# A change to a kernel

A Trainium2 kernel in Tile. Each change is traced through the code before it is run; then its result is given, and at the end why.

## The inputs

From the reference program:

~~~python
D_MODEL = 2048
BATCH = 1
SEQ = 256
DEPTH = 1
MIX_WIDTH = D_MODEL
DIFF_WIDTH = MIX_WIDTH // 2
MLA_WIDTH = MIX_WIDTH - DIFF_WIDTH
DIFF_HEAD_DIM = 64
DIFF_V_DIM = 2 * DIFF_HEAD_DIM
DIFF_HEADS = DIFF_WIDTH // DIFF_V_DIM
DIFF_ROT_DIM = DIFF_HEAD_DIM // 4
ROPE_THETA = 500000.0
LAMBDA_INIT_STD = 0.1
MLA_V_DIM = 128
MLA_HEADS = MLA_WIDTH // MLA_V_DIM
MLA_NOPE_DIM = 128
MLA_ROPE_DIM = 64
MLA_ROPE_THETA = 10000.0
Q_LORA_RANK = D_MODEL // 4
KV_LORA_RANK = D_MODEL // 8
D_FF = 4 * D_MODEL
Q_BLOCK = 128
NORM_EPS = 1e-6
N_MOD = 6
DIFF_Q_COLS = DIFF_HEADS * 2 * DIFF_HEAD_DIM
DIFF_K_COLS = DIFF_HEADS * 2 * DIFF_HEAD_DIM
DIFF_V_COLS = DIFF_HEADS * DIFF_V_DIM
IN_COLS = DIFF_Q_COLS + DIFF_K_COLS + DIFF_V_COLS + Q_LORA_RANK + KV_LORA_RANK + MLA_ROPE_DIM
HEAD_DIM = 128
MOBA_HEADS = 8
MOBA_BLOCK = 256
MOBA_TOPK = 3
DSA_HEADS = 8
IDX_HEADS = 16
IDX_DIM = 64
DSA_TOPK_MAX = 256
D_FF_2 = 4 * D_MODEL
ROPE_THETA_2 = 10000.0
Q_CHUNK = 32
RMS_EPS = 1e-6
def setup_inputs(seed=0):
    out = dict(first_inputs(seed))
    for name, value in second_inputs(seed + 1).items():
        if name != "x":
            out[name + "_2"] = value
    return out
def setup_inputs(seed=0):
    import zlib
    import numpy as np
    out = dict(_drawn_inputs(seed))
    spreads = {}
    factors = {'g_norm_mix': 5.476,
     'lambda_q1': 3.966,
     'lambda_k1': 5.527,
     'lambda_q2': 8.0,
     'lambda_k2': 8.0,
     'g_diff_sub': 4.765,
     'g_q_a': 8.0,
     'g_kv_a': 6.742,
     'g_norm_ffn': 2.827,
     'g_pre_mix_2': 2.905,
     'g_post_mix_2': 16.339,
     'g_pre_ffn_2': 49.662,
     'g_post_ffn_2': 89.151}
    for name, (base, spread) in spreads.items():
        noise = np.random.default_rng([zlib.crc32(name.encode()), seed]).standard_normal(out[name].shape)
        drawn = base * np.exp(spread * noise) if base else spread * noise
        out[name] = __import__('jax').numpy.asarray(drawn.astype(out[name].dtype))
    for name, factor in factors.items():
        out[name] = (out[name] * factor).astype(out[name].dtype)
    return out
~~~

## The kernel

This version passes the check below. Parts that the changes do not touch are left out, as marked.

~~~python
from collections import deque
from contextlib import ExitStack
import numpy as np
import concourse.bass as bass
import concourse.tile as tile
from concourse import mybir
from concourse._compat import with_exitstack
F32 = mybir.dt.float32
F32R = mybir.dt.float32r
I32 = mybir.dt.int32
AF = mybir.ActivationFunctionType
ALU = mybir.AluOpType
AX = mybir.AxisListType
P = 128
D = 2048
T = 256
FF = 8192
CW = 512
EPS = 1e-6
NEG = -1.0e30
# ... lines 21 to 30 stand in the diff
    pieces, where, at = [], {}, 0
    def put(name, v):
        nonlocal at
        v = np.ascontiguousarray(v.reshape(P, -1).astype(f))
        where[name] = (at, v.shape[1])
        at += v.shape[1]
        pieces.append(v)
# ... lines 38 to 55 left out
    return np.concatenate(pieces, axis=1), where
CONST, CONST_AT = _constants()
class Task:
    def __init__(self, gen):
        self.gen = gen
        self.done = False
# ... lines 62 to 66 left out
class Background:
    def __init__(self):
        self.near, self.far = deque(), deque()
# ... lines 70 to 79 left out
    def add_near(self, gen):
        t = Task(gen)
        self.near.append(t)
        return t
# ... lines 84 to 94 left out
def tile_two_blocks(ctx: ExitStack, tc: tile.TileContext, a, const_in, out):
    nc = tc.nc
    consts = ctx.enter_context(tc.tile_pool(name="consts", bufs=1))
    sb = ctx.enter_context(tc.tile_pool(name="sb", bufs=1))
    psum = ctx.enter_context(tc.tile_pool(name="psum", bufs=1, space=bass.MemoryType.PSUM))
    ctx.enter_context(tc.manual_schedule())
    bg = Background()
    def big(name, shape, dt=F32):
        return sb.tile([P] + shape, dt, name=name, tag="big", bufs=N_BIG)
    def small(name, shape, dt=F32):
        return sb.tile([P] + shape, dt, name=name, tag="small", bufs=N_SMALL)
    def tiny(name, n, dt=F32):
        return sb.tile([P, n], dt, name=name, tag="tiny", bufs=24)
    def ps_mm(name):
        return psum.tile([P, CW], F32, name=name, tag="ps", bufs=8)
    def ps_sc(name):
        return psum.tile([P, CW], F32, name=name, tag="ps", bufs=8)
    def ps_tr(name):
        return psum.tile([P, CW], F32, name=name, tag="ps", bufs=8)
# ... lines 114 to 119 left out
    first = CONST_AT["mask"][0]
    c_rows = small("c_rows", [P])[:32]
    for i, n in enumerate(("c", "c_2")):
        nc.sync.dma_start(c_rows[16 * i:16 * i + 16], a[n][0].rearrange("(k p) -> k p", p=P))
    nc.scalar.dma_start(cst[:, :first], const_in[:, :first])
    VECS = ["g_norm_mix", "g_norm_ffn", "g_pre_mix_2", "g_pre_ffn_2", "g_q_a", "g_kv_a", "g_diff_sub"]
    v_rows = small("v_rows", [P])
    v_at, at = {}, 0
    for n in VECS:
        k = a[n].shape[1] // P
        nc.gpsimd.dma_start(v_rows[at:at + k], a[n][0].rearrange("(k p) -> k p", p=P))
        v_at[n] = at
        at += k
    n_v = at
    b_rows = small("b_rows", [P])
    for blk, n in enumerate(("b_ada", "b_ada_2")):
        for half, sec in enumerate((0, 3)):
            r = 64 * blk + 32 * half
            nc.gpsimd.dma_start(b_rows[r:r + 32],
                                a[n][0][sec * D:(sec + 2) * D].rearrange("(k p) -> k p", p=P))
    b_gate = consts.tile([16, CW], F32, name="b_gate")
    for blk, n in enumerate(("b_ada", "b_ada_2")):
        for m in range(2):
            r = 8 * blk + 4 * m
            nc.gpsimd.dma_start(b_gate[r:r + 4], a[n][0][(3 * m + 2) * D:(3 * m + 3) * D]
                                .rearrange("(j c) -> j c", c=CW))
    ones = consts.tile([P, P], F32, name="ones")
    nc.vector.memset(ones, 1.0)
    pt = ps_tr("c_t")
    nc.tensor.transpose(pt[:, :32], c_rows, ident[:32, :32])
    c_col = consts.tile([P, 32], F32, name="c_col")
    nc.vector.tensor_copy(c_col, pt[:, :32])
    c_exp = consts.tile([P, 32], F32, name="c_exp")
    nc.scalar.activation(c_exp, c_col, AF.Exp, scale=-1.0)
    nc.vector.tensor_scalar(c_exp, c_exp, 1.0, None, op0=ALU.add)
    nc.vector.reciprocal(c_exp, c_exp)
    s_col = consts.tile([P, 2, 16], F32, name="s_col")
    nc.vector.tensor_mul(s_col.rearrange("p a k -> p (a k)"), c_col, c_exp)
    x = [big(f"x{t}", [D]) for t in range(2)]
    v_col = consts.tile([P, n_v], F32, name="v_col")
    b_col = consts.tile([P, P], F32, name="b_col")
    lam = consts.tile([P, 1], F32, name="lam")
    g_sub = consts.tile([P, 1], F32, name="g_sub")
    rope_d = consts.tile([P, 2, 3, 8], F32, name="rope_d")
    rope_m = consts.tile([P, 2, 3, 32], F32, name="rope_m")
    cols = {(b, m, w): consts.tile([P, 16], F32, name=f"col{b}{m}{w}")
            for b in range(2) for m in range(2) for w in ("shift", "gain")}
    pos_i = consts.tile([2, P], I32, name="pos_i")
    nc.gpsimd.dma_start(pos_i, a["positions"][0].rearrange("(t p) -> t p", p=P))
    lam_in = small("lam_in", [4, 64])
    for i, n in enumerate(("lambda_q1", "lambda_k1", "lambda_q2", "lambda_k2")):
        nc.gpsimd.dma_start(lam_in[:, i], bass.AP(tensor=a[n].tensor, offset=a[n].offset, ap=[[0, P], [1, 64]]))
    nc.gpsimd.dma_start(cst[:, first:], const_in[:, first:])
# ... lines 173 to 179 left out
    def columns():
        p1 = ps_tr("v_t")
        nc.tensor.transpose(p1[:, :n_v], v_rows[:n_v], ident[:n_v, :n_v])
        nc.vector.tensor_copy(v_col, p1[:, :n_v])
        p2 = ps_tr("b_t")
        nc.tensor.transpose(p2[:, :P], b_rows, ident)
# ... lines 186 to 191 stand in the diff
        nc.vector.tensor_mul(pr, l4[:, :, 0], l4[:, :, 1])
        ls = tiny("lam_s", 2)
        nc.vector.reduce_sum(ls, pr, axis=AX.X)
# ... lines 195 to 197 left out
        nc.vector.tensor_scalar(lam, lam, LAMBDA_INIT, None, op0=ALU.add)
# ... lines 199 to 204 left out
        ang = small("ang", [2, 40])
        o_d, o_m = CONST_AT["inv_d"][0], CONST_AT["inv_m"][0]
        assert o_m == o_d + 8
        for t in range(2):
            nc.vector.tensor_scalar(ang[:, t], cst[:, o_d:o_d + 40], pos[:, t:t + 1], None, op0=ALU.mult)
        turns = small("turns", [2, 40])
        magic = 12582912.0
        nc.vector.tensor_scalar(turns, ang, 0.15915494309189535, magic, op0=ALU.mult, op1=ALU.add)
        nc.vector.tensor_scalar(turns, turns, -magic, None, op0=ALU.add)
# ... lines 214 to 216 left out
        for c in (c1, c2, c3):
            nc.vector.scalar_tensor_tensor(ang, turns, -c, ang, op0=ALU.mult, op1=ALU.add)
# ... lines 219 to 222 left out
        nc.scalar.activation(hs, ang, AF.Sin, scale=0.5)
# ... lines 224 to 232 left out
    setup_columns = (nothing, columns)
    setup_tables = (nothing, set_tables)
# ... lines 235 to 255 left out
        for _ in range(3):
# ... lines 257 to 265 left out
    def finished(gen):
        while True:
            try:
                next(gen)
            except StopIteration as e:
                return e.value
    def in_turn(*gens):
        gens = list(gens)
        while gens:
            for g in list(gens):
                try:
                    next(g)
                except StopIteration:
                    gens.remove(g)
# ... lines 280 to 308 left out
    class Acts:
        def __init__(self, name, nk):
            self.name, self.tiles = name, [None] * (-(-nk // 4))
# ... lines 312 to 321 left out
        def need(self, k, t):
            pass
    class NormActs(Acts):
        def __init__(self, name, src, rstd, gain, shift, before=None):
            super().__init__(name, 16)
            self.src, self.rstd, self.gain, self.shift, self.before = src, rstd, gain, shift, before
            self.done = [0, 0]
            self.r = {}
            self.scaled = {}
        def prepare(self, t):
            if t not in self.r:
                self.r[t] = None
                self.r[t] = yield from self.rstd(t)
                self.scale(0, t)
                yield
        def scale(self, j, t):
# ... lines 338 to 363 left out
        def need(self, k, t):
            if self.before is not None:
                self.upto(k // 4, t)
                return
            self.upto(k // 4, t, *([self.prepare(1)] if k == 0 and t == 0 else []))
            if t == 1:
                for u in range(2):
                    self.upto((k + 2) // 4, u)
    class Group:
        def __init__(self, name, w, row, nk, col, n, acts, post=None, pre=None, mode="B", post_t=None,
                     head=False, tail=False):
            self.name, self.w, self.row, self.nk, self.col, self.n = name, w, row, nk, col, n
            self.acts, self.post, self.pre, self.mode, self.post_t = acts, post, pre, mode, post_t
            self.head, self.tail = head, tail
# ... lines 378 to 415 left out
    class Piece:
        def __init__(self, g, k0, nk):
            self.g, self.k0, self.nk = g, k0, nk
            r = g.row + k0 * P
            self.src = g.w[r:r + nk * P, g.col:g.col + g.n].rearrange("(k p) c -> p k c", p=P)
            self.n = g.n
            self.slot = "split"
        def process(self):
            if self.slot == "big":
                both = big("w0", [2, self.nk, self.n], F32R)
                self.hi, self.lo = both[:, 0], both[:, 1]
            else:
                self.hi = sb.tile([P, self.nk, self.n], F32R, name="wh", tag="wh", bufs=N_SPLIT)
                self.lo = sb.tile([P, self.nk, self.n], F32R, name="wl", tag="wl", bufs=N_SPLIT)
            nc.scalar.activation(self.hi, self.raw, AF.Copy)
            nc.vector.tensor_sub(self.lo, self.raw, self.hi)
            del self.raw
    def consume(pieces):
        g = pieces[0].g
        if pieces[0].k0 == 0 and not g.head:
            g.begin()
        last = pieces[-1].k0 + pieces[-1].nk == g.nk
        if len(pieces) == 1:
            p = pieces[0]
            for i in range(p.nk):
                g.mm(p.k0 + i, p.hi[:, i], p.lo[:, i], (0, 1))
                bg.step()
            if last and g.post_t is not None:
                g.post_t(g.ps[0], 0)
                g.post_t(g.ps[1], 1)
        else:
            for t in range(2):
                for p in pieces:
                    for i in range(p.nk):
                        g.mm(p.k0 + i, p.hi[:, i], p.lo[:, i], (t,))
                        if i % 2:
                            bg.step()
                if last and g.post_t is not None:
                    g.post_t(g.ps[t], t)
        for p in pieces:
            del p.hi, p.lo
        if last:
            if g.post is not None:
                g.post(g.ps)
            g.ps = None
    def wait_steps(n=3):
        for _ in range(n):
            yield
    def row_chunk(name, v, j):
        g = small(name, [CW])
        nc.gpsimd.dma_start(g, bass.AP(tensor=v.tensor, offset=v.offset + j * CW, ap=[[0, P], [1, CW]]))
        return g
    class Modulation:
        def __init__(self, blk, sec, j):
            self.blk, self.sec, self.j = blk, sec, j
            self.w = a["w_ada" if blk == 0 else "w_ada_2"][0]
# ... lines 472 to 477 stand in the diff
            if self.kind == "gate" and self.blk == 1:
                self.gpost = row_chunk("gpost", a["g_post_mix_2" if self.sec == 2 else "g_post_ffn_2"], self.j)
        def finish(self):
            blk, m, j, acc = self.blk, self.sec // 3, self.j, self.acc
            if self.kind == "gate":
                i = 8 * blk + 4 * m + j
                nc.vector.scalar_tensor_tensor(acc[0:16], b_gate, ident[0:16, i:i + 1], acc[0:16],
                                               op0=ALU.mult, op1=ALU.add)
                yield from wait_steps()
                ps = ps_tr("gate_ps")
                nc.tensor.matmul(ps, ones, acc, start=True, stop=True)
                if (blk, m) not in gates:
                    gates[blk, m] = big(f"gate{blk}{m}", [D])
                dst = gates[blk, m][:, j * CW:(j + 1) * CW]
                if blk == 0:
                    nc.scalar.activation(dst, ps, AF.Copy)
                else:
                    nc.vector.tensor_mul(dst, ps, self.gpost)
            else:
                if self.auto:
                    yield from wait_steps()
                ps = ps_tr("mod_ps")
                for s in range(4):
                    nc.tensor.matmul(ps[:, s:s + 1], acc[:, s * P:(s + 1) * P], ones[:, 0:1],
                                     start=s == 0, stop=s == 3)
                r = 64 * blk + 32 * m + (16 if self.kind == "gain" else 0) + 4 * j
                dst = cols[blk, m, self.kind][:, 4 * j:4 * j + 4]
                nc.vector.tensor_add(dst, ps[:, 0:4], b_col[:, r:r + 4])
                if self.kind == "gain":
                    g = v_at[(("g_norm_mix", "g_norm_ffn"), ("g_pre_mix_2", "g_pre_ffn_2"))[blk][m]] + 4 * j
                    nc.vector.scalar_tensor_tensor(dst, dst, 1.0, v_col[:, g:g + 4],
                                                   op0=ALU.add, op1=ALU.mult)
            del self.acc
            self.done = True
    class ModPiece:
        n, nk = CW, 2
        def __init__(self, mod, k0):
            self.mod, self.k0 = mod, k0
# ... lines 516 to 540 stand in the diff
    def load(p):
        if isinstance(p, Call):
            p.load()
# ... lines 544 to 550 stand in the diff
    def to_heads(src, dst, h0, t, n=4):
        ps = ps_tr("hd_t")
        for i in range(n):
            nc.tensor.transpose(ps[:, i * P:(i + 1) * P], src[:, i * P:(i + 1) * P], ident)
        nc.scalar.activation(dst[:, h0:h0 + n, t * P:(t + 1) * P],
                             ps[:, :n * P].rearrange("p (h q) -> p h q", h=n), AF.Copy)
    def neg_max(src, dst, scale):
        m = tiny("mx", dst.shape[-1])
        nc.vector.reduce_max(m, src, axis=AX.X)
        nc.vector.tensor_scalar(dst, m, -scale, None, op0=ALU.mult)
    def attn_causal(heads, qT, kT, v, msk, acts, scale):
        msk = msk()
        e_t, p_t = {}, {}
        def scores(h):
            ps = ps_sc("s")
            nc.tensor.matmul(ps[:, 0:P], qT[:, h, 0:P], kT[:, h, 0:P], start=True, stop=False)
            nc.tensor.matmul(ps[:, P:3 * P], qT[:, h, P:T], kT[:, h, :], start=False, stop=True)
            s = small("s", [3 * P])
            nc.vector.tensor_add(s, ps[:, :3 * P], msk)
            nm = tiny("nm", 2)
            mx = tiny("mx", 2)
            nc.vector.reduce_max(mx[:, 0:1], s[:, 0:P], axis=AX.X)
            nc.vector.reduce_max(mx[:, 1:2], s[:, P:3 * P], axis=AX.X)
            nc.vector.tensor_scalar(nm, mx, -scale, None, op0=ALU.mult)
            sm = tiny("sm", 2)
            for t, sl in ((0, slice(0, P)), (1, slice(P, 3 * P))):
# ... lines 577 to 587 stand in the diff
            pT = small("pT", [3 * P])
            nc.scalar.activation(pT, ps[:, :3 * P], AF.Copy)
            p_t[h] = pT
        def values(h):
            pT = p_t.pop(h)
            ps = ps_sc("o")
# ... lines 594 to 606 stand in the diff
        neg_max(ps, nm, scale)
        e = small(name, [2, T])
        sm = tiny("sm", 2)
        for t in range(2):
            nc.scalar.activation(e[:, t], ps[:, t], AF.Exp, bias=nm[:, t:t + 1], scale=scale,
                                 accum_out=sm[:, t:t + 1])
        return e, sm
    def turn_full(e):
        ps = ps_tr("p_t")
        for kt in range(2):
            for t in range(2):
                nc.tensor.transpose(ps[:, kt * T + t * P:kt * T + (t + 1) * P],
                                    e[:, t, kt * P:(kt + 1) * P], ident)
        pT = small("pT", [2, T])
        nc.scalar.activation(pT.rearrange("p a b -> p (a b)"), ps, AF.Copy)
        return pT
    def attn_mla(qn, kn, qr, kr, v, acts):
        scale = 192.0 ** -0.5
        e_t, p_t = {}, {}
        def scores(h):
            ps = ps_sc("s")
            for t in range(2):
                o = ps[:, t * T:(t + 1) * T]
                tt = slice(t * P, (t + 1) * P)
# ... lines 631 to 642 stand in the diff
            for kt in range(2):
# ... lines 644 to 650 stand in the diff
        def scores(c):
            def f(h):
                rows = slice(64 * c, 64 * c + 64)
                ps = ps_sc("s")
                for t in range(2):
                    nc.tensor.matmul(ps[:, t * T:(t + 1) * T], qT[rows, h, t * P:(t + 1) * P],
# ... lines 657 to 663 stand in the diff
            nc.vector.tensor_scalar(s1, s1, lam, None, op0=ALU.mult)
            for t in range(2):
# ... lines 666 to 672 stand in the diff
            for t in range(2):
                for kt in range(2):
                    nc.tensor.matmul(ps[:, t * P:(t + 1) * P], pT[:, kt, t * P:(t + 1) * P],
                                     v[:, kt, h * P:(h + 1) * P],
                                     start=t == 0 and kt == 0, stop=t == 1 and kt == 1)
            if h % 2 == 0:
                o_t[h // 2] = small("o2", [2, 2, P]), tiny("o2s", 4)
# ... lines 680 to 682 left out
            nc.scalar.activation(o[:, h % 2], ps[:, :T].rearrange("p (t e) -> p t e", t=2), AF.Copy)
        def norm(h):
            if h % 2 == 0:
                return
            o, ss = o_t[h // 2]
            r = inv_rms(ss, 4, P)
            of = o.rearrange("p h t e -> p (h t) e")
            nc.vector.tensor_mul(of, of, r[:, :, None].to_broadcast([P, 4, P]))
        def turn_out(h):
            if h % 2 == 0:
                return
            o, _ = o_t.pop(h // 2)
            ps = ps_tr("o_t")
            for i in range(2):
                for t in range(2):
                    nc.tensor.transpose(ps[:, i * T + t * P:i * T + (t + 1) * P], o[:, i, t], ident)
            for i in range(2):
# ... lines 700 to 706 stand in the diff
                nc.scalar.activation(v()[:, t, j * CW:(j + 1) * CW], ps[t], AF.Copy)
        return post
    def lazily(name, shape):
# ... lines 710 to 714 left out
    order = []
    mods = []
    def add(*groups):
        lists = [[Piece(g, k, min(2, g.nk - k)) for k in range(0, g.nk, 2)] for g in groups]
        if len(lists) > 1:
            while any(lists):
                for l in lists:
                    for _ in range(2):
                        order.append([l.pop(0)])
            return
        l, g = lists[0], groups[0]
        if g.head:
            order.append([l.pop(0) for _ in range(EDGE)])
        edge = EDGE if g.tail else 0
        order.extend([p] for p in l[:len(l) - edge])
        if edge:
            order.append(l[len(l) - edge:])
    def mark():
        return len(order)
    w_in = a["w_in"][0]
    ss_x = consts.tile([P, 2, 4], F32, name="ss_x")
    def sum_x(j, t, src=None, dst=None):
        square_sum((src if src is not None else x[t][:, j * CW:(j + 1) * CW]),
                   (dst if dst is not None else ss_x)[:, t, j:j + 1])
    def rstd_steps(ss, t):
        s = tiny("ssx", 1)
        nc.vector.reduce_sum(s, ss[:, t], axis=AX.X)
        yield
# ... lines 743 to 753 stand in the diff
        def post(ps):
            s = tiny("sl", 2)
# ... lines 756 to 759 left out
            for t in range(2):
                l = small("lat", [dim])
                nc.scalar.activation(l, ps[t][:, :dim], AF.Copy, scale=r[:, t:t + 1])
                xs.append(l)
            if name == "ckv":
                kr = small("kr", [2, 192])
# ... lines 766 to 771 left out
            def later():
                yield from wait_steps()
                nk = dim // P
                acts = S[name] = Acts(name, nk)
                for k2 in range(0, nk, 2):
# ... lines 777 to 797 left out
    def diff_qk(name, j):
        dst = lazily(name, [8, T])
        def post(ps):
# ... lines 801 to 807 left out
            def later():
                yield from wait_steps()
# ... lines 810 to 814 left out
    def q_b_post(i):
        qn = lazily("mla_qn", [8, T])
        def post(ps):
# ... lines 818 to 822 left out
            def later():
                yield from wait_steps()
# ... lines 825 to 833 left out
    def kv_b_post(i):
        kn, v = lazily("mla_kn", [8, T]), lazily("mla_v", [2, 8 * P])
        def post(ps):
# ... lines 837 to 839 left out
            if i == 3:
# ... lines 841 to 843 left out
                def run():
                    yield from wait_for(*waits)
                    yield from attn_mla(q, k, [S.pop(("mla_qr", i)) for i in range(2)], S.pop("mla_kr"), w, acts)
                S["t_mla"] = bg.add_far(run())
        return post
    def acts_of(name, nk):
        def get():
            if name not in S:
                S[name] = Acts(name, nk)
            return S[name]
        return get
    def wait_for(*tasks):
        while not all(t.done for t in tasks):
            yield
    def diff_half(half):
        waits = (S["t_dq"], S["t_dk"])
        def run():
            yield from wait_for(*waits)
            yield from attn_diff(half, S["dq"], S["dk"], S["dv"], acts_of("o_diff", 8)())
        S["t_diff"] = bg.add_far(run())
# ... lines 864 to 869 left out
    def diff_groups(j):
        return [Group("dq", w_in, 0, 16, j * CW, CW, get("h"), diff_qk("dq", j), begin_1 if j == 0 else None),
                Group("dk", w_in, 0, 16, 1024 + j * CW, CW, get("h"), diff_qk("dk", j)),
# ... lines 873 to 882 stand in the diff
    for i in range(4):
        add(Group("kv_b", a["w_kv_b"][0], 0, 2, i * 512, 512, get("ckv"), kv_b_post(i),
                  (lambda: bg.drain(S["t_ckv"])) if i == 0 else None, "C"))
    w_out = a["w_out"][0]
    def residual_1(j, last):
        def post_t(ps, t):
            xc = x[t][:, j * CW:(j + 1) * CW]
            tmp = small("res", [CW])
# ... lines 891 to 894 left out
            if last and j == 3 and t == 0:
                S["next"] = NormActs("h2", x, lambda t: rstd_steps(ss_x, t), cols[0, 1, "gain"],
                                     cols[0, 1, "shift"])
                finished(S["next"].prepare(0))
        return post_t
    for j in range(4):
        add(Group("out_d", w_out, 0, 8, j * CW, CW, get("o_diff"), None,
                  (lambda: bg.drain(S["t_diff"])) if j == 0 else None, post_t=residual_1(j, False)))
    for j in range(4):
        add(Group("out_m", w_out, 1024, 8, j * CW, CW, get("o_mla"), None,
                  (lambda: bg.drain(S["t_mla"])) if j == 0 else None, post_t=residual_1(j, True), tail=j == 3))
    n_mix1 = mark()
    def feed_forward(blk, begin, before_last, finish):
        w1, w2 = (a[n + ("_2" if blk else "")][0] for n in ("w_ff1", "w_ff2"))
# ... lines 909 to 969 left out
    def finish_1(ps, j, t):
        bg.drain(S["t_res"])
# ... lines 972 to 1007 left out
    def roped(name, j, table, heads, half):
        dst = lazily(name, [8, T])
        def post(ps):
# ... lines 1011 to 1016 left out
            def later():
                yield from wait_steps()
# ... lines 1019 to 1024 left out
    def idx_post(ps):
# ... lines 1026 to 1031 left out
        def later():
            yield from wait_steps()
# ... lines 1034 to 1037 left out
            S["k_idx"] = small("k_idx", [2, T])
            nc.scalar.activation(S["k_idx"].rearrange("p a b -> p (a b)"), pst, AF.Copy)
            yield
        waits = (S["t_qi"], bg.add_near(later()))
        def run():
            yield from wait_for(*waits)
            yield from index()
        bg.add_far(run())
    def index():
        qi, k_idx = S.pop("qi"), S.pop("k_idx")
        score = S["score"] = small("score", [3 * P])
        rel = {}
        def dots(h):
# ... lines 1051 to 1054 left out
            r = rel[h] = small("rel", [3 * P])
            nc.scalar.activation(r, ps[:, :3 * P], AF.Relu)
        def weigh(h):
            r = rel.pop(h)
            for t, sl in ((0, slice(0, P)), (1, slice(P, 3 * P))):
                w = w_idx[:, t, h:h + 1]
                if h == 0:
                    nc.vector.tensor_scalar(score[:, sl], r[:, sl], w, None, op0=ALU.mult)
# ... lines 1063 to 1069 stand in the diff
                m8 = tiny("m8", 8)
                nc.vector.max(m8, score[:, sl])
                nc.vector.match_replace(score[:, sl], m8, score[:, sl], TAKEN)
            yield
        nc.vector.tensor_scalar(score, score, TAKEN, None, op0=ALU.is_equal)
        nc.vector.tensor_scalar(score, score, -1.0, -NEG, op0=ALU.add, op1=ALU.mult)
        nc.vector.tensor_tensor(score, score, mask, op=ALU.min)
        yield
    for j in range(2):
        add(Group("qi", w_in2, 0, 16, 6144 + j * CW, CW, get("h"), roped("qi", j, "64", 8, 32),
                  begin_2 if j == 0 else None, head=j == 0))
    add(Group("ki", w_in2, 0, 16, 7168, 80, get("h"), idx_post))
    def causal_half(pre, j):
        base = copy_values(lazily(pre + "v", [2, 8 * P]), j)
        def post(ps):
            base(ps)
            waits = (S["t_" + pre + "q"], S["t_" + pre + "k"])
            def run():
                yield from wait_for(*waits)
                q, k, v = (S[pre + c] for c in "qkv")
                yield from attn_causal(range(4 * j, 4 * j + 4), q, k, v,
                                       lambda: S["score"] if pre == "dsa" else mask,
                                       acts_of("o_" + pre, 8)(), P ** -0.5)
            S["t_" + pre] = bg.add_far(run())
        return post
    for pre, c0 in (("dsa", 3072), ("moba", 0)):
        for j in range(2):
# ... lines 1097 to 1099 left out
            add(Group(pre + "v", w_in2, 0, 16, c0 + 2048 + j * CW, CW, get("h"), causal_half(pre, j),
                      (lambda: bg.drain(S["t_dsa"])) if pre == "moba" and j == 0 else None))
# ... lines 1102 to 1117 left out
    def gated(pre, j):
        def post(ps):
            bg.drain(S["t_ge"])
# ... lines 1121 to 1128 left out
            if pre == "moba":
                y = S["y"]
                def later():
                    yield from wait_steps(3 if j < 3 else 0)
# ... lines 1133 to 1147 left out
    def begin_y(pre):
        def pre_f():
            bg.drain(S["t_" + pre])
            if pre == "dsa":
                bg.drain(S["t_moba"])
# ... lines 1153 to 1165 left out
    def begin_o():
        bg.drain(S["t_y", 2])
        S["y"] = [big(f"yo{t}", [D]) for t in range(2)]
        class Wait:
            hi, lo = S["yT"].hi, S["yT"].lo
            def need(self, k, t):
                if k >= 10:
                    bg.drain(S["t_y", 3])
# ... lines 1174 to 1183 left out
    def rstd_4(y):
        def steps(t):
# ... lines 1186 to 1192 left out
            return (yield from rstd_steps(ss_x, t))
        return steps
    for j in range(4):
        add(Group("w_o", a["w_o_2"][0], 0, 16, j * CW, CW, get("yw"), None, begin_o if j == 0 else None,
                  post_t=o_post(j), tail=j == 3))
    n_mix2 = mark()
    def begin_ff2():
        for n in ("h", "yT", "yw", "o_dsa", "o_moba", "y"):
            S.pop(n)
        gates.pop((1, 0))
        S["h"] = S.pop("next")
    def before_last_2(j):
        if j == 0:
            S["yg"] = [big(f"yg{t}", [D]) for t in range(2)]
    def finish_2(ps, j, t):
# ... lines 1208 to 1212 left out
        if j == 3:
            r = finished(rstd_steps(ss_y, t))
            for i in range(4):
                sl = slice(i * CW, (i + 1) * CW)
                nc.vector.scalar_tensor_tensor(x[t][:, sl], S["yg"][t][:, sl], r, x[t][:, sl],
                                               op0=ALU.mult, op1=ALU.add)
# ... lines 1219 to 1238 stand in the diff
        return [Modulation(blk, s, j) for s in secs for j in range(4)]
    place(section(0, 2, 3, 4), n_start - 2, n_mix1 - 12)
    place(section(0, 5) + section(1, 0, 1) + section(1, 3), n_mix1 + 16, n_blk1 - 24)
    place(section(1, 4) + section(1, 2), n_blk1 + 24, n_gates)
    place(section(1, 5), n_mix2 + 16, n_mix2 + 150)
    stream, flat, at_stream = [], [], []
    stream.extend(after[-1])
    for i, bundle in enumerate(order):
        for p in bundle:
            if i < n_start:
                p.slot = "big"
            at_stream.append(len(stream))
            flat.append(p)
# ... lines 1252 to 1273 stand in the diff
    "lambda_q2", "lambda_k2", "g_diff_sub", "g_q_a", "w_q_b", "g_kv_a", "w_kv_b", "w_out",
    "g_norm_ffn", "w_ff1", "w_ff2", "g_final", "c_2", "w_ada_2", "b_ada_2", "g_pre_mix_2",
# ... lines 1276 to 1278 left out
def kernel(**inputs):
    import concourse.bacc as bacc
    from concourse.bass_utils import run_bass_kernel_spmd
    nc = bacc.Bacc("TRN2", target_bir_lowering=False, num_devices=1)
    arrays, args = {}, {}
    for name in _INS:
        v = np.ascontiguousarray(inputs[name])
        arrays[f"in_{name}"] = v
        args[name] = nc.dram_tensor(f"in_{name}", v.shape, mybir.dt.from_np(v.dtype),
                                    kind="ExternalInput").ap()
    arrays["constants"] = CONST
    const_in = nc.dram_tensor("constants", CONST.shape, F32, kind="ExternalInput").ap()
    out = nc.dram_tensor("out", (1, T, D), F32, kind="ExternalOutput").ap()
# ... lines 1292 to 1295 left out
~~~

## The check

Each version is built for the chip and then run in the instruction-level simulator with its race detector on. The run must end, and the outputs must be finite and agree with the reference within bounds. A version can fail by a data race, a semaphore race, a deadlock, NaN or inf, wrong values, a read of memory that it has not written, or a refusal by the build. The simulator fills memory that was never written with NaN and refuses most reads of bytes that still belong to an earlier tile. Tile gives a tile its slot at its first write; tiles of one tag take their slots in the order in which the code first writes them, while other ready work may be reordered; a deadlock over slots is found when the kernel is built.

## Change 1, to the kernel above

~~~diff
--- before.py
+++ after.py
@@ -21,10 +21,10 @@
 TAKEN = -3.0e38
 LAMBDA_INIT = 0.8 - 0.6
 N_BIG = 13
-N_SMALL = 18
-N_RAW = 6
+N_SMALL = 14
+N_RAW = 5
+N_MOD = 3
 N_SPLIT = 4
-N_START = 7
 EDGE = 2
 def _constants():
     f = np.float32
@@ -186,6 +186,12 @@
         nc.vector.tensor_copy(b_col, p2[:, :P])
         nc.vector.tensor_scalar(g_sub, v_col[:, v_at["g_diff_sub"]:v_at["g_diff_sub"] + 1],
                                 1.0 - LAMBDA_INIT, None, op0=ALU.mult)
+        S["first"] = NormActs("h1", x, lambda t: rstd_steps(ss_x, t), cols[0, 0, "gain"],
+                              cols[0, 0, "shift"], scale_columns)
+        in_turn(S["first"].prepare(0), S["first"].prepare(1))
+    def scale_columns(j):
+        for kind in ("shift", "gain"):
+            finished(start_mods[kind, j].finish())
     def set_tables():
         pr = small("lam_pr", [2, 64])
         l4 = lam_in.rearrange("p (a b) d -> p a b d", b=2)
@@ -472,6 +478,7 @@
             self.b = a["b_ada" if blk == 0 else "b_ada_2"][0]
             self.kind = ("shift", "gain", "gate")[sec % 3]
             self.auto = True
+            self.engine = nc.gpsimd
             self.pieces = [ModPiece(self, k) for k in range(0, 16, 2)]
             self.done = False
         def load_vectors(self):
@@ -516,25 +523,20 @@
             c = mod.sec * D + mod.j * CW
             self.src = mod.w[k0 * P:(k0 + 2) * P, c:c + CW].rearrange("(k p) c -> p k c", p=P)
         def process(self):
+            mod = self.mod
             if self.k0 == 0:
-                self.mod.acc = small("acc", [CW])
-            if self.mod.first:
-                return
-            both = (self.mod.partner.pieces[self.k0 // 2], self)
+                mod.acc = small("acc", [CW])
             for i in range(2):
-                for p in both:
-                    p.add(i)
-            for p in both:
-                del p.raw
-                if self.k0 == 14 and p.mod.auto:
-                    bg.add_near(p.mod.finish())
-        def add(self, i):
-            mod, k = self.mod, self.k0 + i
-            sc = s_col[:, mod.blk, k:k + 1]
-            if k == 0:
-                nc.vector.tensor_scalar(mod.acc, self.raw[:, i], sc, None, op0=ALU.mult)
-            else:
-                nc.vector.scalar_tensor_tensor(mod.acc, self.raw[:, i], sc, mod.acc, op0=ALU.mult, op1=ALU.add)
+                k = self.k0 + i
+                sc = s_col[:, mod.blk, k:k + 1]
+                if k == 0:
+                    mod.engine.tensor_scalar(mod.acc, self.raw[:, i], sc, None, op0=ALU.mult)
+                else:
+                    mod.engine.scalar_tensor_tensor(mod.acc, self.raw[:, i], sc, mod.acc,
+                                                    op0=ALU.mult, op1=ALU.add)
+            del self.raw
+            if self.k0 == 14 and mod.auto:
+                bg.add_near(mod.finish())
     class Call:
         def __init__(self, f):
             self.load, self.process = f
@@ -544,7 +546,8 @@
             return
         if isinstance(p, ModPiece) and p.k0 == 14:
             p.mod.load_vectors()
-        p.raw = sb.tile([P, 2, CW], F32, name="raw", tag="raw", bufs=N_RAW)[:, :p.nk, :p.n]
+        tag, bufs = ("mod", N_MOD) if isinstance(p, ModPiece) else ("raw", N_RAW)
+        p.raw = sb.tile([P, 2, CW], F32, name="raw", tag=tag, bufs=bufs)[:, :p.nk, :p.n]
         nc.sync.dma_start(p.raw, p.src)
     gates = {}
     S = {}
@@ -577,11 +580,13 @@
                 nc.scalar.activation(s[:, sl], s[:, sl], AF.Exp, bias=nm[:, t:t + 1], scale=scale,
                                      accum_out=sm[:, t:t + 1])
             e_t[h] = (s, sm)
-        def turn(h):
-            s, sm = e_t.pop(h)
+        def norm(h):
+            s, sm = e_t[h]
             nc.vector.reciprocal(sm, sm)
             for t, sl in ((0, slice(0, P)), (1, slice(P, 3 * P))):
                 nc.vector.tensor_scalar(s[:, sl], s[:, sl], sm[:, t:t + 1], None, op0=ALU.mult)
+        def turn(h):
+            s, _ = e_t.pop(h)
             ps = ps_tr("p_t")
             for i in range(3):
                 nc.tensor.transpose(ps[:, i * P:(i + 1) * P], s[:, i * P:(i + 1) * P], ident)
@@ -594,13 +599,15 @@
             nc.tensor.matmul(ps[:, 0:T], v[:, 0, h * P:(h + 1) * P], pT[:, 0:T], start=True, stop=False)
             nc.tensor.matmul(ps[:, P:T], v[:, 1, h * P:(h + 1) * P], pT[:, T:3 * P], start=False, stop=True)
             split_out(ps[:, 0:T], acts.hi(h), acts.lo(h))
-        yield from pipeline(heads, ((0, scores), (2, turn), (3, values)))
-    def pipeline(items, stages):
+        yield from pipeline(heads, [[(0, scores)], [(1, turn)], [(2, values), (0, norm)]])
+    def pipeline(items, units):
         n = len(items)
-        for i in range(n + stages[-1][0]):
-            for d, f in stages:
-                if 0 <= i - d < n:
-                    f(items[i - d])
+        for i in range(n + max(d for u in units for d, _ in u)):
+            for u in units:
+                todo = [(f, items[i - d]) for d, f in u if 0 <= i - d < n]
+                for f, item in todo:
+                    f(item)
+                if todo:
                     yield
     def softmax_rows(ps, scale, name):
         nm = tiny("nm", 2)
@@ -631,12 +638,13 @@
                 nc.tensor.matmul(o, qn[:, h, tt], kn[:, h, :], start=t == 0, stop=False)
                 nc.tensor.matmul(o, qr[h // 4][:, h // 2 % 2, tt], kr[:, h % 2, :], start=False, stop=t == 1)
             e_t[h] = softmax_rows(ps.rearrange("p (t k) -> p t k", t=2), scale, "e")
+        def norm(h):
+            e, sm = e_t[h]
+            nc.vector.reciprocal(sm, sm)
+            for t in range(2):
+                nc.vector.tensor_scalar(e[:, t], e[:, t], sm[:, t:t + 1], None, op0=ALU.mult)
         def turn(h):
-            e, sm = e_t.pop(h)
-            nc.vector.reciprocal(sm, sm)
-            for t in range(2):
-                nc.vector.tensor_scalar(e[:, t], e[:, t], sm[:, t:t + 1], None, op0=ALU.mult)
-            p_t[h] = turn_full(e)
+            p_t[h] = turn_full(e_t.pop(h)[0])
         def values(h):
             pT = p_t.pop(h)
             ps = ps_sc("o")
@@ -644,7 +652,7 @@
                 nc.tensor.matmul(ps[:, :T], v[:, kt, h * P:(h + 1) * P], pT[:, kt],
                                  start=kt == 0, stop=kt == 1)
             split_out(ps[:, :T], acts.hi(h), acts.lo(h))
-        yield from pipeline(range(8), ((0, scores), (2, turn), (3, values)))
+        yield from pipeline(range(8), [[(0, scores)], [(1, turn)], [(2, values), (0, norm)]])
     def attn_diff(half, qT, kT, v, acts):
         scale = 64.0 ** -0.5
         e_t, p_t, o_t = {}, {}, {}
@@ -657,7 +665,7 @@
                                      kT[rows, h, :], start=t == 0, stop=t == 1)
                 e_t[h, c] = softmax_rows(ps.rearrange("p (t k) -> p t k", t=2), scale, f"e{c}")
             return f
-        def turn(h):
+        def subtract(h):
             (e0, s0), (e1, s1) = e_t.pop((h, 0)), e_t.pop((h, 1))
             nc.vector.reciprocal(s0, s0)
             nc.vector.reciprocal(s1, s1)
@@ -666,7 +674,9 @@
                 nc.vector.tensor_scalar(e1[:, t], e1[:, t], s1[:, t:t + 1], None, op0=ALU.mult)
                 nc.vector.scalar_tensor_tensor(e0[:, t], e0[:, t], s0[:, t:t + 1], e1[:, t],
                                                op0=ALU.mult, op1=ALU.subtract)
-            p_t[h] = turn_full(e0)
+            e_t[h] = e0
+        def turn(h):
+            p_t[h] = turn_full(e_t.pop(h))
         def values(h):
             pT = p_t.pop(h)
             ps = ps_sc("o")
@@ -700,7 +710,8 @@
                 k = h - 1 + i
                 finished(split_scaled(ps[:, i * T:(i + 1) * T], acts.hi(k), acts.lo(k), g_sub, None))
         yield from pipeline(range(4 * half, 4 * half + 4),
-                            ((0, scores(0)), (0, scores(1)), (1, turn), (2, values), (2, norm), (3, turn_out)))
+                            [[(0, scores(0))], [(0, scores(1))], [(1, turn), (3, turn_out)],
+                             [(2, values), (0, subtract), (2, norm)]])
     def copy_values(v, j):
         def post(ps):
             for t in range(2):
@@ -743,11 +754,7 @@
         return (yield from inv_rms_steps(s, 1, D))
     start_mods = {}
     def begin_1():
-        def before(j):
-            for kind in ("shift", "gain"):
-                for _ in start_mods[kind, j].finish():
-                    pass
-        S["h"] = NormActs("h1", x, lambda t: rstd_steps(ss_x, t), cols[0, 0, "gain"], cols[0, 0, "shift"], before)
+        S["h"] = S.pop("first")
     def get(name):
         return lambda: S[name]
     def lat_post(name, dim, gname):
@@ -873,10 +880,10 @@
                 Group("dv", w_in, 0, 16, 2048 + j * CW, CW, get("h"), dv_post(j))]
     add(*diff_groups(0))
     n_start = mark()
+    for g in diff_groups(1):
+        add(g)
     add(Group("q_lat", w_in, 0, 16, 3072, 512, get("h"), lat_post("cq", 512, "g_q_a")))
     add(Group("kv_lat", w_in, 0, 16, 3584, 320, get("h"), lat_post("ckv", 256, "g_kv_a")))
-    for g in diff_groups(1):
-        add(g)
     for i in range(4):
         add(Group("q_b", a["w_q_b"][0], 0, 4, i * 384, 384, get("cq"), q_b_post(i),
                   (lambda: bg.drain(S["t_cq"])) if i == 0 else None, "C"))
@@ -1063,7 +1070,7 @@
                 else:
                     nc.vector.scalar_tensor_tensor(score[:, sl], r[:, sl], w, score[:, sl],
                                                    op0=ALU.mult, op1=ALU.add)
-        yield from pipeline(range(16), ((0, dots), (1, weigh)))
+        yield from pipeline(range(16), [[(0, dots)], [(1, weigh)]])
         nc.vector.tensor_add(score, score, mask)
         for i in range(8):
             for sl in (slice(0, P), slice(P, 3 * P)):
@@ -1219,20 +1226,20 @@
                 nc.sync.dma_start(out[0][t * P:(t + 1) * P, sl], x[t][:, sl])
     feed_forward(1, begin_ff2, before_last_2, finish_2)
     after = {i: [] for i in range(-1, len(order))}
-    def paired(a, b):
-        a.first, b.first, b.partner = True, False, a
+    def in_pairs(a, b):
         return [p for both in zip(a.pieces, b.pieces) for p in both]
     def place(chunks, lo, hi):
-        pieces = [p for i in range(0, len(chunks), 2) for p in paired(*chunks[i:i + 2])]
+        pieces = [p for c in chunks for p in c.pieces]
         for i, p in enumerate(pieces):
             after[lo + (i * (hi - lo)) // len(pieces)].append(p)
     for j in range(4):
         for kind, sec in (("gain", 1), ("shift", 0)):
             c = start_mods[kind, j] = Modulation(0, sec, j)
             c.auto = False
-        after[6 * j - 1].extend(paired(start_mods["gain", j], start_mods["shift", j]))
+            c.engine = nc.vector if kind == "gain" else nc.gpsimd
+        after[6 * j - 1].extend(in_pairs(start_mods["gain", j], start_mods["shift", j]))
         if j < 2:
-            after[6 * j - 1].append(Call((setup_columns, setup_tables)[j]))
+            after[6 * j - 1].insert(14, Call((setup_columns, setup_tables)[j]))
         if j == 0:
             after[-1].insert(6, Call(load_x))
     def section(blk, *secs):
@@ -1252,22 +1259,35 @@
             stream.append(p)
         stream.extend(after[i])
     loaded = processed = used = 0
-    for i, bundle in enumerate(order):
+    live = {Piece: N_RAW, ModPiece: N_MOD, Call: 4}
+    def advance(goal):
+        nonlocal loaded, processed
+        while processed < goal:
+            while loaded < len(stream) and live[type(stream[loaded])] > 0:
+                live[type(stream[loaded])] -= 1
+                load(stream[loaded])
+                loaded += 1
+            stream[processed].process()
+            live[type(stream[processed])] += 1
+            processed += 1
+    quad = n_start // 4
+    for j in range(4):
+        advance(at_stream[quad * j])
+        for bundle in order[quad * (j - 1):quad * j] if j else ():
+            used += len(bundle)
+            consume(bundle)
+        h = S["h" if j else "first"]
+        for t in range(2):
+            h.need(4 * j, t)
+        advance(at_stream[quad * (j + 1) - 1] + 1)
+    for bundle in order[quad * 3:]:
         used += len(bundle)
-        if i < n_start:
-            ahead = min(used + N_START - 1, n_start + N_SPLIT)
-        else:
-            ahead = used + N_SPLIT - len(bundle)
+        ahead = max(n_start, used - len(bundle)) + N_SPLIT
         goal = at_stream[ahead - 1] + 1 if ahead <= len(flat) else len(stream)
         if bundle[0].g.head and bundle[0].k0 == 0:
             bundle[0].g.begin()
             bundle[0].g.x.need(0, 0)
-        while processed < goal:
-            while loaded < min(len(stream), processed + N_RAW):
-                load(stream[loaded])
-                loaded += 1
-            stream[processed].process()
-            processed += 1
+        advance(goal)
         consume(bundle)
 _INS = [
     "x", "c", "positions", "w_ada", "b_ada", "g_norm_mix", "w_in", "lambda_q1", "lambda_k1",
~~~

### Trace

1. The hunks in order, without judgement.
   - Constants: `N_SMALL` 18 to 14, `N_RAW` 6 to 5, new `N_MOD = 3`, `N_START` removed.
   - `columns()` now builds `S["first"]` and runs both `prepare` generators; new `scale_columns`.
   - `Modulation` gains `engine`, by default `nc.gpsimd`.
   - `ModPiece.process` handles one piece alone.
   - `load` gives modulation pieces tag `"mod"`.
   - `attn_causal`, `attn_mla` and `attn_diff` split `turn` into normalisation and transposition; `pipeline` takes units.
   - `begin_1` pops `S["first"]`.
   - `diff_groups(1)` moves ahead of `q_lat` and `kv_lat`.
   - `place` is no longer paired; the setup calls go to index 14.
   - The driver uses `advance`, a `live` table and four quads.

2. Space. A `small` slot holds 512 fp32, 2 KiB; a `raw` or `mod` slot holds 2 x 512 fp32, 4 KiB. Before: 18 x 2 + 6 x 4 = 36 + 24 = 60 KiB. After: 14 x 2 + 5 x 4 + 3 x 4 = 28 + 20 + 12 = 60 KiB. In bytes both are 61440 per partition, so the space is unchanged.

3. New engine operands. `mod.engine.scalar_tensor_tensor(mod.acc, self.raw[:, i], sc, mod.acc, ...)` reads `raw`, `s_col` and `acc`. All are SBUF tiles in fp32, and the output is SBUF, so the ban on GpSimd touching PSUM in the Trainium skill's "PSUM — Partial Sum Buffer" is not met. Each operand starts at partition 0. `acc` is updated in place at equal addresses. The PSUM work in `finish` stays on tensor, vector and scalar. The Trainium skill names no refusal of this opcode on GpSimd; it also does not confirm it, so a residual risk stays.

4. Is the chain over `acc` ordered on GpSimd? Sixteen updates follow each other on the same 16-partition slices per core, and the dependencies on `raw`, `acc` and the later matmul are all tile accesses for which Tile emits waits. The skill page "GPSIMD Engine Reference" warns about reading partitions that another core wrote; here core k reads only what core k wrote. No hand-made semaphore exists in the changed lines.

5. The stream at start. `n_start` is 3 groups x 8 pieces = 24, `quad` 6. `after[-1]` gets 16 pieces in gain/shift pairs, `insert(14, setup_columns)`, then `insert(6, load_x)`: six pieces, `load_x`, eight pieces, `setup_columns`, then the two with `k0 == 14`. That is 18 items, so `at_stream[0]` is 18 and the first `advance` processes them all.

6. Can `advance` process an unloaded item? `live[ModPiece]` is 3: three loads, then the loop stops at the fourth; processing one returns one. If nothing is outstanding, every count is positive and the next item loads. `type(...)` is always `Piece`, `ModPiece` or `Call`. A load into a reused slot is written after the previous tile's process, so its readers precede it in the trace. A middle trip, with loads stopped at a modulation piece, is released when that type's earlier piece is processed. No cycle.

7. `columns` now reads `x` and `ss_x`. Closures `rstd_steps`, `ss_x`, `NormActs`, `S` are all bound before the driver runs. `load_x` is item 6, processed before item 15. Its body is left out; the placement puts its process ahead. `prepare` calls `self.scale(0, t)`, whose body is also left out. Does `scale` call `before(0)`, finishing accumulators that still lack `k0 == 14`? For the second norm `finished(S["next"].prepare(0))` shows that `prepare` ends in a first scaling step, while `need` reaches the rest through `upto`. The printed lines do not show `before` inside `scale`, so no fault is shown.

8. The quads. j=0: `need(0, t)` on `S["first"]` runs after all 18 items, so the chunk-0 gain and shift accumulators are complete. j=1: `advance(at_stream[6])` finishes `after[5]`, the chunk-1 modulations and `setup_tables`; bundles 0 to 5 (`dq`, `dk`, `dv`, two each, k 0 to 3) are consumed; `begin_1` pops `"first"` into `S["h"]`; then `need(4, t)`. j=3: bundles 12 to 17 are consumed after chunk 3's modulations. Then `order[18:]` starts with `used` at 18, and `ahead` is 24 + 4 = 28: four split pieces in four `wh`/`wl` slots. At bundle 25, `ahead` is 25 + 4 = 29, again four unconsumed. Closed.

9. `big` slots at start: `x` 2, at most four tiles of `h1` if each holds four k hi and lo, six `w0` of one quad: 12 of 13. The next quad's six are traced after the previous six were consumed, so the sum does not grow to 18.

10. Big slots after the reorder. During `q_lat` and `kv_lat` `h` is still live while half 1 of the differential attention may write its output: `x` 2, `h` 4, `dq`, `dk`, `dv` 3, `o_diff` 2, one gate, `cq` and `ckv` 2 give 13, if those acts are big tiles. That equals `N_BIG`. The `Acts` allocation lines are left out, so the sum is an estimate that just fits.

11. Pipelines. Causal: trip i runs `scores(i)`, `turn(i-1)`, then `values(i-2)`, `norm(i)`. `turn(0)` at trip 1 follows `norm(0)` at trip 0; `values(0)` at trip 2 follows `turn(0)`. With four heads there are 6 trips; the last runs `values(3)`. `norm` keeps the entry, `turn` pops it. MLA is identical.

12. Diff: trip i runs both `scores`, then `turn(i-1)` and `turn_out(i-3)`, then `values(i-2)`, `subtract(i)`, `norm(i-2)`. `subtract(0)` stores `e_t[0] = e0`, popped by `turn(0)` at trip 1. For h=1 `values` and `norm` run at trip 3 and `turn_out` at trip 4. Trips number n + 3 = 7, so `turn_out(3)` runs at 6. `lam`, read in `subtract`, comes from `set_tables`, processed in `after[5]`. Nothing reads early. `index` keeps its two stages.

13. `small` liveness against 14. Diff holds `e0`, a new `e0` and `e1`, up to two `pT` and one `o2`: about 6 or 7. MLA now holds two `e` and two `pT`, one `e` fewer than the skew of two needed. Beside it come one accumulator in work and one finishing (the pairing used to hold two in work), lat tiles 2 and `kr` 1: 7 + 2 + 3 = 12, plus a possible square scratch. This is tight; exact totals hang on left-out lines of `q_b_post`, `idx_post` and the square sums. If 14 is passed, the build could find a slot cycle, but no printed line proves it.

14. Order of far tasks. `diff_half(1)` waits on the `t_dq` and `t_dk` current at `dv` post; `out_d` drains `t_diff`; `kv_b` drains `t_ckv`, `q_b` drains `t_cq`. Moving the groups earlier brings the differential tasks forward. Modulation chunks keep their ranges in `place`, and `bg.add_near(mod.finish())` still comes at `k0 == 14` for automatic ones; the start ones are finished by `scale_columns`.

15. Weighing: no certain fault appears. The riskiest new access is the early `prepare` inside `columns`, whose input is placed first by `after[-1].insert(6, Call(load_x))`. The largest remaining risk is a slot cycle on `small` or `big` at build; next is a refusal of the GpSimd operation. The forecast is a pass.

Verdict before the run: it passes the check (chance of passing: 68 in 100).

### Result

The version was refused by the build.

~~~text
ValueError: I-142: Engine Pool is invalid for TensorScalarPtr instruction. Must be DVE. A scalar_tensor_tensor runs only on the Vector engine (DVE), and the compiler refuses the program. Use nc.vector.scalar_tensor_tensor
  line 1313, in kernel: tile_two_blocks(tc, args, const_in, out)
  line 1275, in tile_two_blocks: advance(at_stream[quad * j])
  line 1270, in advance: stream[processed].process()
  line 535, in process: mod.engine.scalar_tensor_tensor(mod.acc, self.raw[:, i], sc, mod.acc,
~~~

## Trying a fix

The message refuses scalar_tensor_tensor on Pool: its TensorScalarPtr instruction must be DVE. Step 3 left that as a residual risk. The stream starts with the gain piece on nc.vector, then the shift piece on nc.gpsimd. For that shift piece k = 0 takes tensor_scalar, which the build accepted; k = 1 takes the refused branch, reached from advance(at_stream[0]). The lines that set it off are self.engine = nc.gpsimd and the shift choice of c.engine, together with the call through mod.engine. A repair that keeps the whole work on GpSimd has to supply multiply-accumulate there from accepted operations. Moving the pieces back to nc.vector would undo the change, so the branch itself is split: tensor_scalar scales raw in place and tensor_tensor adds it to acc. No other printed scalar_tensor_tensor goes to GpSimd.

~~~diff
--- before.py
+++ after.py
@@ -532,7 +532,10 @@
                 if k == 0:
                     mod.engine.tensor_scalar(mod.acc, self.raw[:, i], sc, None, op0=ALU.mult)
+                elif mod.engine is nc.vector:
+                    nc.vector.scalar_tensor_tensor(mod.acc, self.raw[:, i], sc, mod.acc,
+                                                   op0=ALU.mult, op1=ALU.add)
                 else:
-                    mod.engine.scalar_tensor_tensor(mod.acc, self.raw[:, i], sc, mod.acc,
-                                                    op0=ALU.mult, op1=ALU.add)
+                    mod.engine.tensor_scalar(self.raw[:, i], self.raw[:, i], sc, None, op0=ALU.mult)
+                    mod.engine.tensor_tensor(mod.acc, self.raw[:, i], mod.acc, op=ALU.add)
             del self.raw
             if self.k0 == 14 and mod.auto:
~~~

The build already took a tensor_scalar with the same kind of scalar on GpSimd, and an elementwise add belongs to that engine. Scaling raw in place needs no slot: each half is read once, and Tile orders the next load after its last use. All operands are fp32 in SBUF from partition 0. The build stopped early, so a slot cycle among the 14 small or 13 big tiles may still be hidden; that is the main remaining risk. Chance of passing: 73 in 100.

The patched version passed the check.

The run confirms that the split form builds and gives values within bounds, though the patched version was not run on a chip. The patch cures the fault for the check and keeps the modulation work on GpSimd. It gives up the fused form there, with one more instruction for each k above 0. The forecast's "each half is read once" is false for those k: the multiplication reads the half, then the addition reads it again. Scaling in place is still safe, because nothing after the multiplication needs the unscaled values.

## Why change 1 failed

The rule comes from the build's message: a `scalar_tensor_tensor` runs only on the Vector engine. Before the change `ModPiece.add` called `nc.vector` for both operations by name, so no engine choice could lead the fused form elsewhere. The build refuses the program at that call, before anything could reach a chip.

On a chip. The build refuses this version, so no program exists and nothing reaches a chip.

The trace in hindsight. Step 3 stopped short. It quoted the deciding call and tested memory, dtype and start partition, but left open whether Pool executes the instruction. It wrote "so a residual risk stays" and went on. Every `Modulation` except the start ones of kind `gain` runs on `nc.gpsimd`, and a single refused call stops the build. Step 15 then ranked a slot cycle above this refusal; the order should have been reversed. A warning was printed: every `scalar_tensor_tensor` printed in the kernel before the change was on `nc.vector`, and the only `nc.gpsimd` calls printed were DMA starts, so no Pool compute form of it had been shown to build.

Step 8 holds in its count: with `used` at 18 before the last loop, `max(n_start, used - len(bundle)) + N_SPLIT` is 28 for bundles 18 to 24, and 29 first at bundle 25. Step 10 adds wrongly: its own terms, 2 + 4 + 3 + 2 + 1 + 2, give 14 and not 13, one above `N_BIG`, so its estimate does not show that the tiles fit. The patched version passed, so no slot cycle that stops the build is present, but the run does not give the totals that steps 9, 10 and 13 estimate.

To carry over. When a change moves an instruction to another engine, check that the engine accepts that instruction at all, separately from operand memory and dtype; a fused `scalar_tensor_tensor` moved to GpSimd is refused by the build.
